# A change to a kernel

A Trainium2 kernel in raw Bass. Each change is traced through the code before it is run; then its result is given, and at the end why.

## The inputs

From the reference program:

~~~python
D_MODEL = 1024
BATCH = 1
SEQ = 256
DEPTH = 1
GDN_HEADS = 8
GDN_DK = 128
GDN_DV = 128
GDN_CONV = 4
GDN_CHUNK = 64
NSA_HEADS = 8
NSA_GROUPS = 2
NSA_DH = 128
CMP_BLOCK = 32
CMP_STRIDE = 16
CMP_HIDDEN = 256
SEL_BLOCK = 64
SEL_TOPN = 16
WINDOW = 512
NSA_Q_BLOCK = 32
FORCE_BONUS = 1000.0
REL_BUCKETS = 32
REL_MAX_DIST = 1024
FFN_HIDDEN = ((8 * D_MODEL + 3 * 256 - 1) // (3 * 256)) * 256
NORM_EPS = 1e-6
GDN_QK_W = GDN_HEADS * GDN_DK
GDN_V_W = GDN_HEADS * GDN_DV
NSA_W = NSA_HEADS * NSA_DH
NSA_KV_W = NSA_GROUPS * NSA_DH
IN_SPLITS = (GDN_QK_W, GDN_QK_W, GDN_V_W, GDN_V_W, GDN_HEADS, GDN_HEADS,
             NSA_W, 6 * NSA_KV_W, 3 * NSA_HEADS, 2 * D_MODEL)
IN_WIDTH = sum(IN_SPLITS)
kernel_name = "hybrid_gdn_nsa_gated_merge_swiglu"
_drawn_inputs = setup_inputs
def setup_inputs(seed: int = 0) -> dict:
    key = jax.random.key(seed)
    ks = jax.random.split(key, 21)
    L = DEPTH
    f32 = jnp.float32
    def nrm(k, shape, scale):
        return jax.random.normal(k, shape, f32) * scale
    dt = jnp.exp(jax.random.uniform(ks[5], (L, GDN_HEADS), f32, math.log(1e-3), math.log(1e-1)))
    return {
        "x": nrm(ks[0], (BATCH, SEQ, D_MODEL), 1.0),
        "norm1_w": 1.0 + nrm(ks[1], (L, D_MODEL), 0.02),
        "w_in": nrm(ks[2], (L, D_MODEL, IN_WIDTH), D_MODEL ** -0.5),
        "conv_w": nrm(ks[3], (L, GDN_CONV, 2 * GDN_QK_W + GDN_V_W), GDN_CONV ** -0.5),
        "a_log": jnp.log(jax.random.uniform(ks[4], (L, GDN_HEADS), f32, 1.0, 16.0)),
        "dt_bias": dt + jnp.log(-jnp.expm1(-dt)),
        "gdn_norm_w": 1.0 + nrm(ks[6], (L, GDN_DV), 0.02),
        "cmp_pe": nrm(ks[7], (L, 2, CMP_BLOCK, NSA_DH), 0.02),
        "cmp_w1": nrm(ks[8], (L, 2, CMP_BLOCK * NSA_DH, CMP_HIDDEN), (CMP_BLOCK * NSA_DH) ** -0.5),
        "cmp_w2": nrm(ks[9], (L, 2, CMP_HIDDEN, NSA_DH), CMP_HIDDEN ** -0.5),
        "q_norm_w": 1.0 + nrm(ks[10], (L, NSA_DH), 0.02),
        "k_norm_w": 1.0 + nrm(ks[11], (L, 3, NSA_DH), 0.02),
        "rel_bias": nrm(ks[12], (REL_BUCKETS, NSA_HEADS), 0.5),
        "w_proj_a": nrm(ks[13], (L, GDN_V_W, D_MODEL), GDN_V_W ** -0.5),
        "w_proj_b": nrm(ks[14], (L, NSA_W, D_MODEL), NSA_W ** -0.5),
        "w_out": nrm(ks[15], (L, D_MODEL, D_MODEL), D_MODEL ** -0.5),
        "norm2_w": 1.0 + nrm(ks[16], (L, D_MODEL), 0.02),
        "w_gate": nrm(ks[17], (L, D_MODEL, FFN_HIDDEN), D_MODEL ** -0.5),
        "w_up": nrm(ks[18], (L, D_MODEL, FFN_HIDDEN), D_MODEL ** -0.5),
        "w_down": nrm(ks[19], (L, FFN_HIDDEN, D_MODEL), FFN_HIDDEN ** -0.5),
    }
def setup_inputs(seed=0):
    import zlib
    import numpy as np
    out = dict(_drawn_inputs(seed))
    spreads = {}
    factors = {'norm1_w': 4.28,
     'gdn_norm_w': 8.0,
     'cmp_pe': 43.521,
     'q_norm_w': 8.0,
     'k_norm_w': 8.0,
     'norm2_w': 13.517,
     'rel_bias': 4.98}
    for name, (base, spread) in spreads.items():
        noise = np.random.default_rng([zlib.crc32(name.encode()), seed]).standard_normal(out[name].shape)
        drawn = base * np.exp(spread * noise) if base else spread * noise
        out[name] = jnp.asarray(drawn.astype(out[name].dtype))
    for name, factor in factors.items():
        out[name] = (out[name] * factor).astype(out[name].dtype)
    return out
~~~

## The kernel

This version passes the check below. Parts that the changes do not touch are left out, as marked.

~~~python
import math
from contextlib import ExitStack
import concourse.bass as bass
import numpy as np
from concourse import mybir
D_MODEL, SEQ = 1024, 256
HEADS, DH = 8, 128
GROUPS = 2
CMP_BLOCK, CMP_STRIDE, CMP_HIDDEN = 32, 16, 256
NCMP = SEQ // CMP_STRIDE - CMP_BLOCK // CMP_STRIDE + 1
CONV = 4
REL_BUCKETS, REL_MAX_DIST = 32, 1024
FFN = ((8 * D_MODEL + 3 * 256 - 1) // (3 * 256)) * 256
EPS = 1e-6
P = 128
TT = SEQ // P
KT = D_MODEL // P
CW = 256
LEVELS = int(math.log2(P))
NEG = -1e30
GQ, GK, GV, GZ = (i * D_MODEL for i in range(4))
GA = 4 * D_MODEL
NQ = GA + 2 * HEADS
NKV = NQ + D_MODEL
KV_W = GROUPS * DH
NGATE = NKV + 6 * KV_W
MGATE = NGATE + 3 * HEADS
NSMALL = 2 * HEADS + 3 * HEADS
ROW_N1, ROW_N2, ROW_GDN, ROW_QN, ROW_KN, ROW_PE = 0, KT, 2 * KT, 2 * KT + 1, 2 * KT + 2, 2 * KT + 5
NROWS = ROW_PE + 2 * CMP_BLOCK
def weight_chunks():
    out = [("gk", i) for i in range(4)] + [("gq", i) for i in range(4)] + [("gv", i) for i in range(4)]
    out += [("kc", 0), ("vc", 0)] + [("cmpk", i) for i in range(4)] + [("nq", i) for i in range(4)]
    out += [("ks", 0)] + [("cmpv", i) for i in range(4)] + [("vs", 0), ("kw", 0), ("vw", 0)] + [("gz", i) for i in range(4)]
    out += [("mga", 0), ("mga", 1), ("pa", 0), ("mga", 2), ("pa", 1), ("mga", 3), ("pa", 2), ("pa", 3)]
    for i in range(4):
        out += [("mgb", i), ("pb", i)]
    out += [("wo", i) for i in range(4)]
    nf = FFN // P
    for j in range(nf // 2):
        out += [("gu", 2 * j), ("gu", 2 * j + 1)]
        if j >= 1:
            out += [("dn", j - 1)]
    out += [("dn", nf // 2 - 1)]
    return out
CHUNKS = weight_chunks()
AT = {k: n for n, k in enumerate(CHUNKS)}
TOKEN_MAJOR = ("ks", "vs", "kw", "vw", "wo")
NO_BANK = ("cmpk", "cmpv", "dn")
COPIED = ("gk", "gq", "gv", "nq", "ks", "vs", "kw", "vw", "kc", "vc")
UNSPLIT = ("cmpk", "cmpv")
BANK_USE, COPY_NO = {}, {}
for _n, (_k, _i) in enumerate(CHUNKS):
    if _k not in NO_BANK:
        BANK_USE[_n] = len(BANK_USE)
    if _k in COPIED:
        COPY_NO[_n] = len(COPY_NO)
BANK_USER = {u: n for n, u in BANK_USE.items()}
SPLIT = [n for n, (k, _) in enumerate(CHUNKS) if k not in UNSPLIT]
SPLIT_NO = {n: s for s, n in enumerate(SPLIT)}
LAST_OF_KIND = (("pb", 3), ("wo", 3))
SUB = 16
NSUB = P // SUB
FIRST_LEVEL = int(math.log2(SUB))
STAGES = ["row", "kt", "vt", "knT", "gram", "kq", "m1t", "at"]
BEFORE_SOLVE, SOLVE_AFTER, SOLVE_GAP = len(STAGES), 5, 13
# ... lines 67 to 69 left out
NB = 4
GRING = 3
def stage_use(name, b):
    return NB * STAGES.index(name) + b
FIRST_STAGE_SLOT = AT["gv", 3] + 1
UNITS = [(h, t) for h in range(HEADS) for t in range(TT)]
FIRST_UNIT_SLOT = AT["gz", 1]
def slot_stages(n, half):
    if (n, half) == (AT["mga", 0], 1):
        return ["ot"]
    i = 2 * (n - FIRST_STAGE_SLOT) + half
    if BEFORE_SOLVE <= i < BEFORE_SOLVE + SOLVE_GAP:
        return []
    i -= SOLVE_GAP if i >= BEFORE_SOLVE else 0
    return [STAGES[i]] if 0 <= i < len(STAGES) - 1 else []
def slot_solves(n, half):
    return 2 * (n - FIRST_STAGE_SLOT) + half == BEFORE_SOLVE + SOLVE_AFTER
W2_K, TURN_KC, LOGITS_C, TURN_PC, W2_V, TURN_KS, TURN_KW = 0, 1, 2, 3, 7, 8, 9
MISC_SLOTS = {W2_K: (AT["nq", 1], 0), TURN_KC: (AT["nq", 2], 0), LOGITS_C: (AT["cmpv", 1], 1),
# ... lines 89 to 91 left out
def slot_misc(n, half):
    return [m for m, where in MISC_SLOTS.items() if where == (n, half)]
def slot_units(n, half):
    i = 2 * (n - FIRST_UNIT_SLOT) + half
    return [i] if 0 <= i < len(UNITS) + 3 else []
def hybrid_block(nc, x, norm1_w, w_in, conv_w, a_log, dt_bias, gdn_norm_w, cmp_pe, cmp_w1, cmp_w2,
# ... lines 98 to 100 left out
    ALU, ACT, AX = mybir.AluOpType, mybir.ActivationFunctionType, mybir.AxisListType
    ctx = ExitStack()
    with ctx:
        KB = 1024
        base = 16512
        cursor = [base]
        def at(name, addr, shape, dt=f32):
            return nc.alloc_sbuf_tensor_at(name, shape, dt, offset=addr)
        def take(nbytes):
            a = cursor[0]
            cursor[0] += (nbytes + 31) // 32 * 32
            return a
        def own(name, shape, dt=f32):
            n = int(np.prod(shape[1:])) * (1 if dt == u8 else 4)
            return at(name, take(n), shape, dt)
        NRAW, NSPL = 3, 2
        raw = [own(f"raw{i}", [P, KT, CW]) for i in range(NRAW)]
        w_hi = [own(f"w_hi{i}", [P, KT, CW], f32r) for i in range(NSPL)]
        w_lo = [own(f"w_lo{i}", [P, KT, CW], f32r) for i in range(NSPL)]
        h_hi, h_lo = own("h_hi", [P, KT, SEQ], f32r), own("h_lo", [P, KT, SEQ], f32r)
        yb_at = take(16 * KB)
        yb_hi, yb_lo = at("yb_hi", yb_at, [P, KT, SEQ], f32r), at("yb_lo", yb_at + 8 * KB, [P, KT, SEQ], f32r)
        cmp_raw = at("cmp_raw", yb_at, [P, 2, GROUPS, SEQ])
        flat = at("flat", yb_at + 4 * KB, [P, CMP_BLOCK, 32])
        sel4 = at("sel4", yb_at + 8 * KB, [P, 32])
        key_tok = at("key_tok", yb_at + 12 * KB, [P, 2, 4, DH])
        pcT = at("pcT", yb_at, [NCMP, 16, P])
        arena = take(72 * KB)
        def ar(i, name, shape=(P, 16, P), dt=f32, off=0):
            return at(name, arena + i * 8 * KB + off, list(shape), dt)
        kT, qT, vT, kn, ET, AXb, ATb, Db, DTb = (ar(i, n) for i, n in enumerate(
            ["kT", "qT", "vT", "kn", "ET", "AXb", "ATb", "Db", "DTb"]))
        x_sb = ar(0, "x_sb", (P, TT, D_MODEL))
        xn_sb = ar(1, "xn_sb", (P, TT, D_MODEL))
        cin = [ar(5, f"cin{i}", (P, 2, SEQ + 8), off=i * 2112) for i in range(2)]
        cacc = [ar(6, f"cacc{i}", (P, 2, SEQ), off=i * 2 * KB) for i in range(2)]
        cth = [ar(6, f"cth{i}", (P, 2, SEQ), off=(2 + i) * 2 * KB) for i in range(2)]
        csq = [ar(7, f"csq{i}", (P, 2, SEQ), off=i * 2 * KB) for i in range(2)]
        ya_hi, ya_lo = ar(5, "ya_hi", (P, KT, SEQ), f32r), ar(6, "ya_lo", (P, KT, SEQ), f32r)
        mix = ar(7, "mix", (P, KT, SEQ))
        mix_hi, mix_lo = ar(3, "mix_hi", (P, KT, SEQ), f32r), ar(4, "mix_lo", (P, KT, SEQ), f32r)
        x1 = ar(0, "x1", (P, TT, D_MODEL))
        x1n = ar(1, "x1n", (P, TT, D_MODEL))
        sg = [ar(2, f"sg{i}", (P, SEQ), off=i * KB) for i in range(2)]
        gu = [ar(2, f"gu{i}", (P, SEQ), off=(2 + i) * KB) for i in range(2)]
        g_hi = [ar(8, f"g_hi{i}", (P, SEQ), f32r, off=i * KB) for i in range(4)]
        g_lo = [ar(8, f"g_lo{i}", (P, SEQ), f32r, off=(4 + i) * KB) for i in range(4)]
        out_sb = ar(1, "out_sb", (P, TT, D_MODEL))
        pmix = ar(8, "pmix", (P, 2, SEQ))
        z_at = cursor[0]
        zsT = own("zsT", [P, HEADS, SEQ])
        cmp2 = at("cmp2", z_at, [P, 2, 2, DH])
        kc = at("kc", z_at + 2 * KB, [NCMP, GROUPS, DH])
        pc = at("pc", z_at + 3 * KB, [P, HEADS, TT, NCMP])
        pcm = at("pcm", z_at + 4 * KB, [P, HEADS, TT])
        pcs = at("pcs", z_at + 4 * KB + 64, [P, HEADS, TT])
        sub_m = at("sub_m", z_at + 5 * KB, [P, SUB * SUB])
        sub_t = at("sub_t", z_at + 6 * KB, [P, SUB * SUB])
        sub_tt = at("sub_tt", z_at + 7 * KB, [P, SUB * SUB])
        nqT = own("nqT", [P, HEADS, SEQ])
        bias_up = at("bias_up", cursor[0] - 8 * KB, [P, HEADS, SEQ])
        bias_g = own("bias_g", [P, HEADS, SEQ])
        ksT, kwT = own("ksT", [P, GROUPS, SEQ]), own("kwT", [P, GROUPS, SEQ])
# ... lines 164 to 205 left out
        ps = [ctx.enter_context(nc.psum_tensor(f"ps{i}", [P, 512], f32)) for i in range(8)]
# ... lines 207 to 209 left out
        def sem(name):
            return ctx.enter_context(nc.semaphore(name))
        raw_in = [sem(f"raw_in{i}") for i in range(NRAW)]
        hi_done, lo_done = sem("hi_done"), sem("lo_done")
        half_done = sem("half_done")
# ... lines 215 to 223 left out
        tr_ready, h_hi_done, h_lo_done = sem("tr_ready"), sem("h_hi_done"), sem("h_lo_done")
# ... lines 225 to 229 left out
        et_ready, kf_ready, ss_ready, on_ready = (sem(n) for n in (
            "et_ready", "kf_ready", "ss_ready", "on_ready"))
        sub_out, sub_in, solved, sub_back, diag_in = (sem(n) for n in (
            "sub_out", "sub_in", "solved", "sub_back", "diag_in"))
        small_raw, small_mm = sem("small_raw"), sem("small_mm")
        o_ready, of_ready, zt, zs_done = sem("o_ready"), sem("of_ready"), sem("zt"), sem("zs_done")
        nq_sq = sem("nq_sq")
        key_in, key_n = sem("key_in"), sem("key_n")
        flat_done = sem("flat_done")
        m_pe, m_out = sem("m_pe"), sem("m_out")
        hid_raw, hid_mm, hid_th, hid_done, pc_s, pc_e = (sem(n) for n in ("hid_raw", "hid_mm", "hid_th", "hid_done", "pc_s", "pc_e"))
        l_mm, s_done, e_done, p_done, t_mm, t_out, v_mm, v_out = (sem(n) for n in (
            "l_mm", "s_done", "e_done", "p_done", "t_mm", "t_out", "v_mm", "v_out"))
        ya_hi_done, ya_lo_done, yb_hi_done, yb_lo_done = (sem(n) for n in ("ya_hi_done", "ya_lo_done", "yb_hi_done", "yb_lo_done"))
        mg_done, pa_done, pb_read, mix_done, mix_hi_done, mix_lo_done = (sem(n) for n in (
            "mg_done", "pa_done", "pb_read", "mix_done", "mix_hi_done", "mix_lo_done"))
        x1_done, sg_done, gu_done, g_hi_done, g_lo_done, fin = (sem(n) for n in (
            "x1_done", "sg_done", "gu_done", "g_hi_done", "g_lo_done", "fin"))
        def wait_bank(eng, n):
            if n not in BANK_USE or BANK_USE[n] < 2:
                return
            m = BANK_USER[BANK_USE[n] - 2]
            kind, i = CHUNKS[m]
            if kind in COPIED:
                eng.wait_ge(copied, COPY_NO[m] + 1)
            elif kind in ("mga", "mgb"):
                eng.wait_ge(mg_done, i + 1 + (4 if kind == "mgb" else 0))
            else:
                eng.wait_ge({"gz": zs_done, "pa": pa_done, "pb": pb_read, "wo": x1_done, "gu": gu_done}[kind], i + 1)
        def chunk_source(n):
            kind, i = CHUNKS[n]
            wide = lambda w, c: w.rearrange("(k p) n -> p k n", p=P)[:, :, c:c + CW]
            first = {"gk": GK, "gq": GQ, "gv": GV, "gz": GZ, "nq": NQ, "kc": NKV, "vc": NKV + KV_W, "ks": NKV + 2 * KV_W,
                     "vs": NKV + 3 * KV_W, "kw": NKV + 4 * KV_W, "vw": NKV + 5 * KV_W, "mga": MGATE, "mgb": MGATE + D_MODEL}
            if kind in first:
                return [(slice(0, CW), wide(w_in[0], first[kind] + i * CW))]
            if kind in ("pa", "pb", "wo"):
                return [(slice(0, CW), wide({"pa": w_proj_a, "pb": w_proj_b, "wo": w_out}[kind][0], i * CW))]
            if kind in ("cmpk", "cmpv"):
                w = cmp_w1[0, 0 if kind == "cmpk" else 1].rearrange("(j p) n -> p j n", p=P)
                return [(slice(0, CW), w[:, i * KT:(i + 1) * KT, :])]
            if kind == "gu":
                return [(slice(0, P), w_gate[0].rearrange("(k p) n -> p k n", p=P)[:, :, i * P:(i + 1) * P]),
                        (slice(P, CW), w_up[0].rearrange("(k p) n -> p k n", p=P)[:, :, i * P:(i + 1) * P])]
            return [(None, w_down[0].rearrange("(k p) n -> p k n", p=P)[:, 2 * i:2 * i + 2, :])]
        def tap(k, a, j):
            tile_no = {0: 8, 1: 0, 2: 16}[k // 4] + 2 * (k % 4) + a
            return cols_a[:, j * 24 + tile_no:j * 24 + tile_no + 1]
        def loads_before(n):
            return sum(len(chunk_source(m)) for m in range(n % NRAW, n + 1, NRAW))
        def wait_use(eng, name, b):
            u = stage_use(name, b)
            eng.wait_ge(g_out[u % GRING], u // GRING + 1)
        def level_columns(name):
            return {f"X{LEVELS - 1}": slice(0, P // 2), f"Z{LEVELS - 1}": slice(P // 2, P)}.get(name, slice(0, P))
        def problems(t, b):
            return t[:, 4 * b:4 * b + 4, :]
        def pcol(name, b):
            return col[name][:, 2 * b:2 * b + 2, :].rearrange("p h t -> p (h t)")
        def wide_col(name, b):
            return pcol(name, b).unsqueeze(2).to_broadcast([P, 4, P])
        block = ctx.enter_context(nc.Block())
        @block.sync
        def _(sp):
            sp.dma_start(x_sb[:], x[0].rearrange("(t p) d -> p t d", p=P)).then_inc(x_in, 16)
            sp.dma_start(ident[:], c_ident).then_inc(ident_in, 16)
            def load_chunk(n):
                if n >= NRAW:
                    m = n - NRAW
                    if m in SPLIT_NO:
                        sp.wait_ge(hi_done, SPLIT_NO[m] + 1)
                        sp.wait_ge(lo_done, SPLIT_NO[m] + 1)
                    else:
                        sp.wait_ge(half_done, 2 * m + 2)
                for where, src in chunk_source(n):
                    r = raw[n % NRAW]
                    dst = r[:, :, where] if where is not None else r[:].rearrange("p k c -> p (k c)").rearrange("p (k c) -> p k c", k=2)
                    sp.dma_start(dst, src).then_inc(raw_in[n % NRAW], 16)
# ... lines 308 to 311 left out
            for i in range(4):
                sp.wait_ge(fin, i + 1)
                t, c = i // 2, i % 2
                sp.dma_start(out[0].rearrange("(t p) d -> p t d", p=P)[:, t, c * 512:(c + 1) * 512],
# ... lines 316 to 364 left out
        def _(act):
            count = [0]
            def link(ins):
                count[0] += 1
                ins.then_inc(act_step, 1)
                act.wait_ge(act_step, count[0])
            act.dma_start(rows_a[:], conv_w[0].rearrange("j (c p) -> (j c) p", p=P)).then_inc(vec_in, 16)
            act.dma_start(rows_b[ROW_N1:ROW_N1 + KT, :], norm1_w[0].rearrange("(k p) -> k p", p=P)).then_inc(vec_in, 16)
            act.dma_start(rows_b[ROW_N2:ROW_N2 + KT, :], norm2_w[0].rearrange("(k p) -> k p", p=P)).then_inc(vec_in, 16)
            act.dma_start(rows_b[ROW_GDN:ROW_GDN + 1, :], gdn_norm_w).then_inc(vec_in, 16)
            act.dma_start(rows_b[ROW_QN:ROW_QN + 1, :], q_norm_w).then_inc(vec_in, 16)
# ... lines 376 to 382 left out
            def split_hi(n):
                if n not in SPLIT_NO:
                    return
                s = SPLIT_NO[n]
                act.wait_ge(raw_in[n % NRAW], 16 * loads_before(n))
                if s >= NSPL:
                    act.wait_ge(half_done, 2 * SPLIT[s - NSPL] + 2)
                nc.scalar.activation(w_hi[s % NSPL][:], raw[n % NRAW][:], ACT.Copy).then_inc(hi_done, 1)
            act.wait_ge(x_in, 16)
            for t in range(TT):
                nc.scalar.activation(xn_sb[:, t, :], x_sb[:, t, :], ACT.Square, accum_out=scol["x"][:, t:t + 1]).then_inc(xss, 1)
            split_hi(0)
            act.wait_ge(small_in, 32)
            nc.scalar.activation(wsm_hi[:], wsm[:], ACT.Copy).then_inc(pre_act, 1)
            for k in range(KT):
                act.wait_ge(tr_ready, k // 2 + 1)
                if k == 0:
                    act.wait_ge(pre_dve, 2)
                nc.scalar.activation(h_hi[:, k, :], ps[2 + k // 2][:, (k % 2) * SEQ:(k % 2 + 1) * SEQ], ACT.Copy,
                                     scale=cols_b[:, ROW_N1 + k:ROW_N1 + k + 1]).then_inc(h_hi_done, 1)
            act.wait_ge(pre_pe, 4)
            nc.scalar.activation(small_ch[:], ps[1][0:NSMALL, 0:SEQ], ACT.Copy).then_inc(small_raw, 1)
            def small_gates():
                act.wait_ge(cols_ready, 1)
                link(nc.scalar.activation(col["t0"][:], col["t0"][:], ACT.Exp))
                link(nc.scalar.activation(col["t0"][:], col["t0"][:], ACT.Ln, bias=ones[:, 0:1]))
                act.wait_ge(misc_in, 96)
                nc.scalar.activation(par[:, 0, :], par[:, 0, :], ACT.Exp)
                nc.scalar.activation(col["beta"][:], small[:, :, HEADS:2 * HEADS].rearrange("p t h -> p h t"), ACT.Tanh, scale=0.5)
                nc.scalar.activation(gates[:], small[:, :, 2 * HEADS:], ACT.Tanh, scale=0.5).then_inc(pre_act, 1)
            def decay_factors():
                act.wait_ge(cols_ready, 2)
                nc.scalar.activation(col["eg"][:], col["gc"][:], ACT.Exp)
                nc.scalar.activation(col["kf"][:], col["gl"][:], ACT.Exp).then_inc(pre_act, 1)
            def evacuate(n):
                kind, i = CHUNKS[n]
                if n not in BANK_USE:
                    return
                u = BANK_USE[n]
                bank = stream_ps[u % 2][:].rearrange("p (a c) -> p a c", a=2)
                act.wait_ge(half_done, 2 * n + 2)
                if kind in ("gk", "gq", "gv"):
                    k = {"gk": 0, "gq": 4, "gv": 8}[kind] + i
                    if k >= 2:
                        act.wait_ge(conv_done, k - 1)
                    else:
                        act.wait_ge(pre_dve, 1)
                    nc.scalar.activation(cin[k % 2][:, :, CONV - 1:CONV - 1 + SEQ], bank, ACT.Copy)
                    for a in range(2):
                        ins = nc.scalar.activation(cacc[k % 2][:, a, :], bank[:, a, :], ACT.Copy, scale=tap(k, a, CONV - 1))
                    ins.then_inc(copied, 1)
                elif kind == "gz":
                    if i == 0:
                        act.wait_ge(colsum, 12)
                    else:
                        act.wait_ge(zs_done, i)
                    nc.scalar.activation(gate_t[:], bank, ACT.Tanh, scale=0.5).then_inc(zt, 1)
                elif kind == "nq":
                    nc.scalar.activation(nqT[:, 2 * i:2 * i + 2, :], bank, ACT.Copy).then_inc(copied, 1)
                    act.wait_ge(copied, COPY_NO[n] + 1)
                    if i >= 1:
                        act.wait_ge(colsum, 8 + i)
                    nc.scalar.activation(nsq[:], nqT[:, 2 * i:2 * i + 2, :], ACT.Square).then_inc(nq_sq, 1)
                elif kind in ("ks", "kw"):
                    j = 0 if kind == "ks" else 1
                    nc.scalar.activation(key_tok[:, j, :, :].rearrange("p a d -> p (a d)"), stream_ps[u % 2][:], ACT.Copy).then_inc(copied, 1)
                    act.wait_ge(copied, COPY_NO[n] + 1)
                    for q in range(4):
                        nc.scalar.activation(sc[j][:].rearrange("p a c -> p (a c)")[:, q * DH:(q + 1) * DH], key_tok[:, j, q, :], ACT.Square,
                                             accum_out=ksum[:, 4 * j + q:4 * j + q + 1]).then_inc(key_in, 1)
                elif kind in ("vs", "vw"):
                    dst = vs if kind == "vs" else vw
                    nc.scalar.activation(dst[:].rearrange("p t g d -> p (t g d)"), stream_ps[u % 2][:], ACT.Copy).then_inc(copied, 1)
                elif kind in ("kc", "vc"):
                    j = 0 if kind == "kc" else 1
                    nc.scalar.activation(cmp_raw[:, j, :, :], bank, ACT.Copy).then_inc(copied, 1)
                elif kind in ("mga", "mgb"):
                    j = i + (4 if kind == "mgb" else 0)
                    if kind == "mga" and i != 1:
                        act.wait_ge(pa_done if i else zs_done, i - 1 if i else 4)
                    elif kind == "mgb":
                        act.wait_ge(pb_read if i >= 2 else pa_done, i - 1 if i >= 2 else 3 + i)
                    nc.scalar.activation(gates_t[i % 2][:], bank, ACT.Tanh, scale=0.5).then_inc(mg_done, 1)
                elif kind == "gu":
                    if i >= 2:
                        act.wait_ge(gu_done, i - 1)
                    nc.scalar.activation(sg[i % 2][:], bank[:, 0, :], ACT.Silu).then_inc(sg_done, 1)
            def evacuate_late(n):
                kind, i = CHUNKS[n]
                if kind == "wo":
                    act.wait_ge(x1_done, i + 1)
                    for t in range(TT):
                        c = slice(i * CW, (i + 1) * CW)
                        nc.scalar.activation(x1n[:, t, c], x1[:, t, c], ACT.Square, accum_out=xs[:, t, i:i + 1]).then_inc(xss, 1)
                elif kind == "pb":
                    act.wait_ge(mix_done, i + 1)
                    nc.scalar.activation(mix_hi[:, 2 * i:2 * i + 2, :], mix[:, 2 * i:2 * i + 2, :], ACT.Copy, scale=0.5).then_inc(mix_hi_done, 1)
                elif kind == "gu":
                    act.wait_ge(gu_done, i + 1)
                    if i >= 4:
                        act.wait_ge(half_done, 2 * AT["dn", (i - 4) // 2] + 1 + i % 2)
                    nc.scalar.activation(g_hi[i % 4][:], gu[i % 2][:], ACT.Copy).then_inc(g_hi_done, 1)
            def conv_step(k, part):
                if part == 0:
                    act.wait_ge(conv_acc, k + 1)
                    nc.scalar.activation(cth[k % 2][:], cacc[k % 2][:], ACT.Tanh, scale=0.5).then_inc(conv_th, 1)
                elif k < 8:
                    act.wait_ge(conv_done, k + 1)
                    if k >= 2:
                        act.wait_ge(colsum, k - 1)
                    src = (kT if k < 4 else qT)[:, 4 * (2 * (k % 4)) // 2:4 * (2 * (k % 4)) // 2 + 4, :]
                    nc.scalar.activation(csq[k % 2][:].rearrange("p a (t c) -> p (a t) c", t=TT), src, ACT.Square).then_inc(conv_sq, 1)
            def gdn(name):
                for b in range(NB):
# ... lines 497 to 502 left out
                    elif name in ("knT", "at") or name[0] in "XT":
                        dst = {"k": kT, "a": ATb, "X": AXb, "T": DTb}[name[0]]
                        act.wait_ge(g_mm, u + 1)
                        c = level_columns(name)
                        nc.scalar.activation(problems(dst, b)[:, :, c], b4[:, :, c], ACT.Copy).then_inc(done, 1)
                    elif name == "w0":
                        act.wait_ge(g_mm, u + 1)
                        link(nc.scalar.activation(problems(AXb, b)[:, 0:4:2, :], b4[:, 0:2, :], ACT.Copy))
                        nc.scalar.activation(problems(Db, b)[:, 1:4:2, :], b4[:, 2:4, :], ACT.Copy, scale=-1.0).then_inc(done, 1)
                    elif name == "v1":
                        act.wait_ge(g_mm, u + 1)
# ... lines 514 to 527 left out
            def misc(m):
# ... lines 529 to 534 left out
                elif m == TURN_KC:
                    act.wait_ge(m_pe, m + 1)
                    nc.scalar.activation(kcT[:, :, 0:NCMP], log_ps[:, 0:32].rearrange("p (g c) -> p g c", g=GROUPS)[:, :, 0:NCMP],
                                         ACT.Copy, scale=wk[:, 0:1]).then_inc(m_out, 1)
                elif m == W2_V:
                    act.wait_ge(m_pe, m + 1)
                    nc.scalar.activation(vc[:].rearrange("p g d -> p (g d)"), log_ps[0:NCMP, 0:GROUPS * DH], ACT.Copy).then_inc(m_out, 1)
                elif m == LOGITS_C:
                    act.wait_ge(pc_s, 1)
                    nc.scalar.activation(pc[:], pc[:], ACT.Exp).then_inc(pc_e, 1)
                elif m >= TURN_PC:
                    act.wait_ge(m_pe, m + 1)
                    q = 4 * (m - TURN_PC)
                    nc.scalar.activation(pcT[:, q:q + 4, :], log_ps[0:NCMP, :].rearrange("p (a c) -> p a c", a=4), ACT.Copy).then_inc(m_out, 1)
            def hidden(c):
                act.wait_ge(hid_mm, c + 1)
                nc.scalar.activation(hid[:, c, :, :].rearrange("p a m -> p (a m)"), ps[7][:, 0:64], ACT.Tanh, scale=0.5).then_inc(hid_th, 1)
            def unit(i):
# ... lines 553 to 560 left out
                if 2 <= i < len(UNITS) + 2:
# ... lines 562 to 566 left out
                    nb = 2 * (t + 1)
                    nc.scalar.activation(pt[j % 2][:, 0:nb, :], pt_ps[:].rearrange("p (a c) -> p a c", a=4)[:, 0:nb, :], ACT.Copy).then_inc(t_out, 1)
                if i >= 3:
                    j = i - 3
                    h, t = UNITS[j]
                    act.wait_ge(v_mm, j + 1)
                    nc.scalar.activation(nqT[:, h, t * P:(t + 1) * P], pv_ps[:, 0:P], ACT.Copy).then_inc(v_out, 1)
            def second_norm():
                for k in range(KT):
                    act.wait_ge(tr_ready, 4 + k // 2 + 1)
                    nc.scalar.activation(h_hi[:, k, :], ps[2 + k // 2][:, (k % 2) * SEQ:(k % 2 + 1) * SEQ], ACT.Copy,
                                         scale=cols_b[:, ROW_N2 + k:ROW_N2 + k + 1]).then_inc(h_hi_done, 1)
            for n in range(len(CHUNKS) + 1):
                kind, i = CHUNKS[n] if n < len(CHUNKS) else (None, 0)
# ... lines 581 to 602 left out
                if n == AT["mga", 1]:
                    act.wait_ge(zs_done, 4 + NB)
                    for b in range(NB):
                        nc.scalar.activation(ya_hi[:, 2 * b:2 * b + 2, :], zsT[:, 2 * b:2 * b + 2, :], ACT.Copy).then_inc(ya_hi_done, 1)
                for half in range(2):
                    for name in slot_stages(n, half):
                        gdn(name)
                    if n - 1 in (AT["cmpk", 3], AT["cmpv", 3]):
                        c = 0 if n - 1 == AT["cmpk", 3] else 1
                        if half == 0:
                            act.wait_ge(half_done, 2 * n)
                            nc.scalar.activation(hid_tok[:], ps[6][:, 0:CW], ACT.Copy).then_inc(hid_raw, 1)
                        else:
                            hidden(c)
# ... lines 617 to 623 left out
                if n == AT["mgb", 0]:
                    act.wait_ge(v_out, len(UNITS))
                    for b in range(NB):
                        nc.scalar.activation(yb_hi[:, 2 * b:2 * b + 2, :], nqT[:, 2 * b:2 * b + 2, :], ACT.Copy).then_inc(yb_hi_done, 1)
        @block.vector
        def _(dve):
            count = [0]
            def link(ins):
                count[0] += 1
                ins.then_inc(dve_step, 1)
                dve.wait_ge(dve_step, count[0])
            def split_lo(n):
                if n not in SPLIT_NO:
                    return
                s = SPLIT_NO[n]
                dve.wait_ge(raw_in[n % NRAW], 16 * loads_before(n))
                dve.wait_ge(hi_done, s + 1)
                nc.vector.tensor_tensor(w_lo[s % NSPL][:], raw[n % NRAW][:], w_hi[s % NSPL][:].bitcast(f32),
                                        ALU.subtract).then_inc(lo_done, 1)
            def rsqrt(y, xx, u, done=None):
                link(nc.vector.tensor_scalar(u.bitcast(i32), xx.bitcast(i32), 1, None, ALU.logical_shift_right))
                link(nc.vector.tensor_scalar(y.bitcast(i32), u.bitcast(i32), -1, 0x5F3759DF, ALU.mult, ALU.add))
                for k in range(3):
                    link(nc.vector.tensor_tensor(u, y, y, ALU.mult))
                    link(nc.vector.scalar_tensor_tensor(u, u, -0.5, xx, ALU.mult, ALU.mult))
                    last = nc.vector.scalar_tensor_tensor(y, u, 1.5, y, ALU.add, ALU.mult)
                    if done is None or k < 2:
                        link(last)
                    else:
                        last.then_inc(done, 1)
            def normalise(src, dst, norms_before):
                dve.wait_ge(xss, norms_before + TT)
                link(nc.vector.tensor_scalar(scol["x"][:, 2:4], scol["x"][:, 0:2], 1.0 / D_MODEL, EPS, ALU.mult, ALU.add))
                rsqrt(scol["x"][:, 4:6], scol["x"][:, 2:4], scol["x"][:, 6:8])
                for t in range(TT):
                    nc.vector.tensor_scalar(dst[:, t, :], src[:, t, :], scol["x"][:, 4 + t:5 + t], None, ALU.mult).then_inc(xn_done, 1)
            def h_low(before, row):
                for k in range(KT):
                    dve.wait_ge(h_hi_done, before + 2 * (k // 2) + 2)
                    nc.vector.scalar_tensor_tensor(h_lo[:, k, :], ps[2 + k // 2][:, (k % 2) * SEQ:(k % 2 + 1) * SEQ],
                                                   cols_b[:, row + k:row + k + 1], h_hi[:, k, :].bitcast(f32),
                                                   ALU.mult, ALU.subtract).then_inc(h_lo_done, 1)
            nc.vector.memset(cin[0][:, :, 0:3], 0.0)
            nc.vector.memset(cin[1][:, :, 0:3], 0.0).then_inc(pre_dve, 1)
# ... lines 668 to 696 left out
            def decay_factors():
                dve.wait_ge(pre_pe, 5)
                link(nc.vector.tensor_copy(col["gc"][:].rearrange("p h t -> p (h t)"), ps[7][:, 384:400]))
                nc.vector.tensor_tensor(col["gl"][:].rearrange("p h t -> p (h t)"), ps[7][:, 400:416],
                                        col["gc"][:].rearrange("p h t -> p (h t)"), ALU.subtract).then_inc(cols_ready, 1)
                dve.wait_ge(pre_act, 3)
                link(nc.vector.tensor_tensor(col["kf"][:, :, 1], col["beta"][:, :, 1], col["eg"][:, :, 1], ALU.mult))
# ... lines 704 to 718 left out
            def conv_finish(k):
                dve.wait_ge(conv_th, k + 1)
                dst = (kT, qT, vT)[k // 4][:, 4 * (k % 4):4 * (k % 4) + 4, :]
                v = lambda t: t[:].rearrange("p a (t c) -> p (a t) c", t=TT)
                nc.vector.scalar_tensor_tensor(dst, v(cth[k % 2]), 1.0, v(cacc[k % 2]), ALU.add, ALU.mult).then_inc(conv_done, 1)
            def inverse_norm(name, bank, scale, eps, after):
                f = lambda n: col[n][:].rearrange("p h t -> p (h t)")
                link(nc.vector.tensor_scalar(f("t1"), bank[:, 0:16], scale, eps, ALU.mult, ALU.add))
                rsqrt(f(name), f("t1"), f("t2"))
                return nc.vector.tensor_scalar(f(name), f(name), after, None, ALU.mult)
            def gdn(name):
                for b in range(NB):
# ... lines 731 to 774 left out
                    elif name == "ot":
                        dve.wait_ge(zs_done, 4)
                        z = zsT[:, 2 * b:2 * b + 2, :].rearrange("p h (t c) -> p (h t) c", t=TT)
                        nc.vector.scalar_tensor_tensor(z, b4, zw[:], z, ALU.mult, ALU.mult).then_inc(zs_done, 1)
            def solve_diagonal():
                view = lambda t, o, *dims: bass.AP(t[:].tensor, o, [[t.shape[1], P]] + [list(d) for d in dims])
# ... lines 781 to 809 left out
            def keys(j):
                dve.wait_ge(key_in, 4 * j + 4)
                link(nc.vector.tensor_scalar(kr[:, 4 * j:4 * j + 4], ksum[:, 4 * j:4 * j + 4], 1.0 / DH, EPS, ALU.mult, ALU.add))
                rsqrt(scol["c"][:, 4 * j:4 * j + 4], kr[:, 4 * j:4 * j + 4], scol["d"][:, 0:4])
                nc.vector.tensor_tensor(key_tok[:, j, :, :], key_tok[:, j, :, :],
                                        scol["c"][:, 4 * j:4 * j + 4].unsqueeze(2).to_broadcast([P, 4, DH]), ALU.mult).then_inc(key_n, 1)
            def flatten(c):
                dve.wait_ge(copied, COPY_NO[AT["kc" if c == 0 else "vc", 0]] + 1)
                if c == 1:
                    dve.wait_ge(half_done, 2 * AT["cmpk", 3] + 2)
                else:
                    link(nc.vector.tensor_reduce(sel4[:], ident[:].rearrange("p (a m) -> p m a", m=32), AX.X, ALU.add))
# ... lines 822 to 829 left out
            def hidden(c):
                dve.wait_ge(hid_th, c + 1)
                f = hid[:, c, :, :].rearrange("p a m -> p (a m)")
                link(nc.vector.scalar_tensor_tensor(f, f, 1.0, ps[7][:, 0:64], ALU.add, ALU.mult))
                nc.vector.tensor_scalar(hid[:, c, :, :], hid[:, c, :, :], 0.5, None, ALU.mult).then_inc(hid_done, 1)
# ... lines 835 to 878 left out
                    j = i - 1
                    h, t = UNITS[j]
                    w = P * (t + 1)
                    dve.wait_ge(e_done, 2 * j + 2)
                    c2 = slice(2 * (j % 3), 2 * (j % 3) + 2)
                    link(nc.vector.reciprocal(scol["fac"][:, c2], scol["se"][:, c2]))
                    link(nc.vector.tensor_tensor(scol["fac"][:, c2], scol["fac"][:, c2], gates[:, t, 3 * h + 1:3 * h + 3], ALU.mult))
                    for a in range(2):
                        nc.vector.tensor_scalar(sc[j % 3][:, a, 0:w], sc[j % 3][:, a, 0:w], scol["fac"][:, 2 * (j % 3) + a:2 * (j % 3) + a + 1],
                                                None, ALU.mult).then_inc(p_done, 1)
            def evacuate(n):
                kind, i = CHUNKS[n]
                if n not in BANK_USE:
                    return
                u = BANK_USE[n]
                bank = stream_ps[u % 2][:].rearrange("p (a c) -> p a c", a=2)
                if kind == "gz":
                    dve.wait_ge(zt, i + 1)
                    nc.vector.scalar_tensor_tensor(zsT[:, 2 * i:2 * i + 2, :], gate_t[:], 1.0, bank, ALU.add, ALU.mult).then_inc(zs_done, 1)
                elif kind == "pa":
                    dve.wait_ge(mg_done, i + 1)
                    dve.wait_ge(half_done, 2 * n + 2)
                    nc.vector.scalar_tensor_tensor(mix[:, 2 * i:2 * i + 2, :], gates_t[i % 2][:], 1.0, bank, ALU.add, ALU.mult).then_inc(pa_done, 1)
                elif kind == "pb":
                    dve.wait_ge(mg_done, 4 + i + 1)
                    dve.wait_ge(half_done, 2 * n + 2)
                    nc.vector.scalar_tensor_tensor(pmix[:], gates_t[i % 2][:], 1.0, bank, ALU.add, ALU.mult).then_inc(pb_read, 1)
                elif kind == "wo":
                    dve.wait_ge(half_done, 2 * n + 2)
                    dve.wait_ge(xres_in, 16)
                    nc.vector.tensor_tensor(x1[:, :, i * CW:(i + 1) * CW], x1[:, :, i * CW:(i + 1) * CW], bank, ALU.add).then_inc(x1_done, 1)
                elif kind == "gu":
                    dve.wait_ge(sg_done, i + 1)
                    if i >= 2:
                        dve.wait_ge(g_hi_done, i - 1)
                    nc.vector.tensor_tensor(gu[i % 2][:], sg[i % 2][:], bank[:, 1, :], ALU.mult).then_inc(gu_done, 1)
            def evacuate_late(n):
                kind, i = CHUNKS[n]
                if kind == "pb":
                    dve.wait_ge(pb_read, i + 1)
                    nc.vector.tensor_tensor(mix[:, 2 * i:2 * i + 2, :], mix[:, 2 * i:2 * i + 2, :], pmix[:], ALU.add).then_inc(mix_done, 1)
                    dve.wait_ge(mix_hi_done, i + 1)
                    nc.vector.scalar_tensor_tensor(mix_lo[:, 2 * i:2 * i + 2, :], mix[:, 2 * i:2 * i + 2, :], 0.5,
                                                   mix_hi[:, 2 * i:2 * i + 2, :].bitcast(f32), ALU.mult, ALU.subtract).then_inc(mix_lo_done, 1)
                elif kind == "gu":
                    dve.wait_ge(g_hi_done, i + 1)
                    nc.vector.tensor_tensor(g_lo[i % 4][:], gu[i % 2][:], g_hi[i % 4][:].bitcast(f32), ALU.subtract).then_inc(g_lo_done, 1)
            for n in range(len(CHUNKS) + 1):
                kind, _ = CHUNKS[n] if n < len(CHUNKS) else (None, 0)
                if n == 0:
                    split_lo(1)
# ... lines 930 to 997 left out
            for i in range(4):
                dve.wait_ge(half_done, 2 * len(CHUNKS))
                t, c = i // 2, i % 2
                nc.vector.tensor_tensor(out_sb[:, t, c * 512:(c + 1) * 512], x1[:, t, c * 512:(c + 1) * 512], ps[4 + i][:], ALU.add).then_inc(fin, 1)
        @block.tensor
        def _(pe):
            def three(pairs, bank, lhs, rhs, start, stop):
                (lh, ll), (rh, rl) = pairs
                pe.matmul(bank, lhs(lh), rhs(rh), start=start, stop=False)
                pe.matmul(bank, lhs(lh), rhs(rl), start=False, stop=False)
                return pe.matmul(bank, lhs(ll), rhs(rh), start=False, stop=stop)
            def transpose(o, i, n=P):
                return pe.transpose(o, i, ident[0:n, 0:n])
            def to_channels(src, before):
                pe.wait_ge(xn_done, before)
                for k in range(KT):
                    for t in range(TT):
                        o = (k % 2) * SEQ + t * P
                        last = transpose(ps[2 + k // 2][:, o:o + P], src[:, t, k * P:(k + 1) * P])
                    if k % 2:
                        last.then_inc(tr_ready, 1)
# ... lines 1019 to 1027 left out
            for k in range(KT):
                pe.wait_ge(h_hi_done, k + 1)
                pe.wait_ge(h_lo_done, k + 1)
                last = three(((wsm_hi, wsm_lo), (h_hi, h_lo)), ps[1][0:NSMALL, 0:SEQ],
                             lambda a: a[:, k, :], lambda a: a[:, k, :], k == 0, k == KT - 1)
            last.then_inc(pre_pe, 1)
            def decay_columns():
                pe.wait_ge(const_in, 32)
                pe.wait_ge(pre_dve, 5)
                pe.wait_ge(ones_set, 2)
                for t in range(TT):
                    pe.matmul(ps[7][:, 384 + t:400:2], upper[:], col["g"][:, :, t], start=True, stop=True)
                    last = pe.matmul(ps[7][:, 400 + t:416:2], ones_sq[:], col["g"][:, :, t], start=True, stop=True)
                last.then_inc(pre_pe, 1)
            def half_chunk(n, half):
# ... lines 1043 to 1061 left out
                if kind in ("cmpk", "cmpv"):
                    c = 0 if kind == "cmpk" else 1
                    if i == 0 and half == 0:
# ... lines 1065 to 1067 left out
                        else:
                            pe.wait_ge(rq_ready, 1)
                    for j in range(half * KT // 2, (half + 1) * KT // 2):
                        g = 32 * (j % 4)
                        last = pe.matmul(ps[6][g:g + 32, 0:CW], flat[:, i * KT + j, :], raw[n % NRAW][:, j, :],
                                         start=(i == 0 and j < 4), stop=(i == 3 and j >= 4))
                elif kind == "dn":
                    h2, l2 = (w[:].rearrange("p k c -> p (k c)").rearrange("p (k c) -> p k c", k=2) for w in (hi, lo))
                    tile_no = 2 * i + half
                    pe.wait_ge(g_hi_done, tile_no + 1)
                    pe.wait_ge(g_lo_done, tile_no + 1)
                    gh, gl = g_hi[tile_no % 4], g_lo[tile_no % 4]
                    for t in range(TT):
                        for c in range(2):
                            last = three(((gh, gl), (h2, l2)), ps[4 + 2 * t + c][:],
                                         lambda a: a[:, t * P:(t + 1) * P], lambda a: a[:, half, c * 512:(c + 1) * 512],
                                         tile_no == 0, tile_no == FFN // P - 1)
                else:
                    bank = stream_ps[BANK_USE[n] % 2][:, half * SEQ:(half + 1) * SEQ]
                    for k in range(KT):
                        if n == AT["gu", 0] and half == 0:
                            pe.wait_ge(h_hi_done, KT + k + 1)
                            pe.wait_ge(h_lo_done, KT + k + 1)
                        if split and i == 0 and half == 0 and k % 2 == 0:
                            for parts in split:
                                pe.wait_ge(parts, k // 2 + 1)
                        if kind in TOKEN_MAJOR:
                            last = three((acts, (hi, lo)), bank, lambda a: a[:, k, half * P:(half + 1) * P], lambda a: a[:, k, :],
                                         k == 0, k == KT - 1)
                        else:
                            last = three(((hi, lo), acts), bank, lambda a: a[:, k, half * P:(half + 1) * P], lambda a: a[:, k, :],
                                         k == 0, k == KT - 1)
                return last
            def column_sums(sq, bank, first, is_ready, value):
                pe.wait_ge(is_ready, value)
                for a in range(2):
                    for t in range(TT):
                        last = pe.matmul(bank[:, first + 2 * a + t:first + 2 * a + t + 1], sq[:, a, t * P:(t + 1) * P], ones[:, 0:1],
                                         start=True, stop=True)
                last.then_inc(colsum, 1)
            def gdn(name):
                for b in range(NB):
                    u = stage_use(name, b)
                    if name == "ot" and b == GRING:
                        pe.wait_ge(zs_done, 4 + 1)
                    elif u >= GRING:
                        pe.wait_ge(g_out[u % GRING], u // GRING)
# ... lines 1115 to 1256 left out
            for n in range(len(CHUNKS)):
                kind, _ = CHUNKS[n]
                for half in range(2):
                    last = half_chunk(n, half)
                    last.then_inc(half_done, 1)
                    if n == 0 and half == 0:
                        pe.wait_ge(small_raw, 1)
# ... lines 1264 to 1319 left out
INS = ["x", "norm1_w", "w_in", "conv_w", "a_log", "dt_bias", "gdn_norm_w", "cmp_pe", "cmp_w1", "cmp_w2", "q_norm_w", "k_norm_w",
       "rel_bias", "w_proj_a", "w_proj_b", "w_out", "norm2_w", "w_gate", "w_up", "w_down"]
def kernel(**inputs):
# ... lines 1323 to 1327 left out
    args = [nc.dram_tensor("in_" + n, a.shape, mybir.dt.from_np(a.dtype), kind="ExternalInput").ap() for n, a in arrays.items()]
    scratch = nc.dram_tensor("bias_rows", [HEADS, 384], mybir.dt.float32, kind="Internal").ap()
    subs = [nc.dram_tensor(n, [P, SUB * SUB], mybir.dt.float32, kind="Internal").ap() for n in ("sub_a", "sub_d", "sub_dt")]
    out = nc.dram_tensor("out_0", [1, SEQ, D_MODEL], mybir.dt.float32, kind="ExternalOutput").ap()
# ... lines 1332 to 1335 left out
~~~

## The check

Each version is built for the chip and then run in the instruction-level simulator with its race detector on. The run must end, and the outputs must be finite and agree with the reference within bounds. A version can fail by a data race, a semaphore race, a deadlock, NaN or inf, wrong values, a read of memory that it has not written, or a refusal by the build. The simulator fills memory that was never written with NaN and refuses most reads of bytes that still belong to an earlier tile.

## Change 1, to the kernel above

~~~diff
--- before.py
+++ after.py
@@ -46,7 +46,7 @@
 CHUNKS = weight_chunks()
 AT = {k: n for n, k in enumerate(CHUNKS)}
 TOKEN_MAJOR = ("ks", "vs", "kw", "vw", "wo")
-NO_BANK = ("cmpk", "cmpv", "dn")
+NO_BANK = ("cmpk", "cmpv", "dn", "gu")
 COPIED = ("gk", "gq", "gv", "nq", "ks", "vs", "kw", "vw", "kc", "vc")
 UNSPLIT = ("cmpk", "cmpv")
 BANK_USE, COPY_NO = {}, {}
@@ -117,7 +117,8 @@
         raw = [own(f"raw{i}", [P, KT, CW]) for i in range(NRAW)]
         w_hi = [own(f"w_hi{i}", [P, KT, CW], f32r) for i in range(NSPL)]
         w_lo = [own(f"w_lo{i}", [P, KT, CW], f32r) for i in range(NSPL)]
-        h_hi, h_lo = own("h_hi", [P, KT, SEQ], f32r), own("h_lo", [P, KT, SEQ], f32r)
+        h_both = own("h_both", [P, 2, KT, SEQ], f32r)
+        h_hi, h_lo = h_both[:, 0], h_both[:, 1]
         yb_at = take(16 * KB)
         yb_hi, yb_lo = at("yb_hi", yb_at, [P, KT, SEQ], f32r), at("yb_lo", yb_at + 8 * KB, [P, KT, SEQ], f32r)
         cmp_raw = at("cmp_raw", yb_at, [P, 2, GROUPS, SEQ])
@@ -143,6 +144,8 @@
         x1n = ar(1, "x1n", (P, TT, D_MODEL))
         sg = [ar(2, f"sg{i}", (P, SEQ), off=i * KB) for i in range(2)]
         gu = [ar(2, f"gu{i}", (P, SEQ), off=(2 + i) * KB) for i in range(2)]
+        gsum = [ar(2, f"gsum{i}", (P, SEQ), off=(4 + i) * KB) for i in range(2)]
+        usum = [ar(2, f"usum{i}", (P, SEQ), off=(6 + i) * KB) for i in range(2)]
         g_hi = [ar(8, f"g_hi{i}", (P, SEQ), f32r, off=i * KB) for i in range(4)]
         g_lo = [ar(8, f"g_lo{i}", (P, SEQ), f32r, off=(4 + i) * KB) for i in range(4)]
         out_sb = ar(1, "out_sb", (P, TT, D_MODEL))
@@ -243,9 +246,16 @@
         ya_hi_done, ya_lo_done, yb_hi_done, yb_lo_done = (sem(n) for n in ("ya_hi_done", "ya_lo_done", "yb_hi_done", "yb_lo_done"))
         mg_done, pa_done, pb_read, mix_done, mix_hi_done, mix_lo_done = (sem(n) for n in (
             "mg_done", "pa_done", "pb_read", "mix_done", "mix_hi_done", "mix_lo_done"))
-        x1_done, sg_done, gu_done, g_hi_done, g_lo_done, fin = (sem(n) for n in (
-            "x1_done", "sg_done", "gu_done", "g_hi_done", "g_lo_done", "fin"))
+        gside, uside = sem("gside"), sem("uside")
+        x1_done, gsum_done, usum_done, sg_done, gu_done, g_hi_done, g_lo_done, fin = (sem(n) for n in (
+            "x1_done", "gsum_done", "usum_done", "sg_done", "gu_done", "g_hi_done", "g_lo_done", "fin"))
         def wait_bank(eng, n):
+            kind, i = CHUNKS[n]
+            if kind == "gu":
+                if i == 0:
+                    eng.wait_ge(x1_done, 4)
+                elif i >= 2:
+                    eng.wait_ge(usum_done, i - 1)
             if n not in BANK_USE or BANK_USE[n] < 2:
                 return
             m = BANK_USER[BANK_USE[n] - 2]
@@ -255,7 +265,7 @@
             elif kind in ("mga", "mgb"):
                 eng.wait_ge(mg_done, i + 1 + (4 if kind == "mgb" else 0))
             else:
-                eng.wait_ge({"gz": zs_done, "pa": pa_done, "pb": pb_read, "wo": x1_done, "gu": gu_done}[kind], i + 1)
+                eng.wait_ge({"gz": zs_done, "pa": pa_done, "pb": pb_read, "wo": x1_done}[kind], i + 1)
         def chunk_source(n):
             kind, i = CHUNKS[n]
             wide = lambda w, c: w.rearrange("(k p) n -> p k n", p=P)[:, :, c:c + CW]
@@ -416,6 +426,14 @@
                 nc.scalar.activation(col["kf"][:], col["gl"][:], ACT.Exp).then_inc(pre_act, 1)
             def evacuate(n):
                 kind, i = CHUNKS[n]
+                if kind == "gu":
+                    for half, (part, copied_one) in enumerate(((gsum, gside), (usum, uside))):
+                        act.wait_ge(half_done, 2 * n + 1 + half)
+                        if i >= 2:
+                            act.wait_ge(gu_done, i - 1)
+                        nc.scalar.activation(part[i % 2][:], ps[2 * (i % 2) + half][:, SEQ:], ACT.Copy).then_inc(copied_one, 1)
+                    act.wait_ge(gsum_done, i + 1)
+                    nc.scalar.activation(sg[i % 2][:], gsum[i % 2][:], ACT.Silu).then_inc(sg_done, 1)
                 if n not in BANK_USE:
                     return
                 u = BANK_USE[n]
@@ -463,10 +481,6 @@
                     elif kind == "mgb":
                         act.wait_ge(pb_read if i >= 2 else pa_done, i - 1 if i >= 2 else 3 + i)
                     nc.scalar.activation(gates_t[i % 2][:], bank, ACT.Tanh, scale=0.5).then_inc(mg_done, 1)
-                elif kind == "gu":
-                    if i >= 2:
-                        act.wait_ge(gu_done, i - 1)
-                    nc.scalar.activation(sg[i % 2][:], bank[:, 0, :], ACT.Silu).then_inc(sg_done, 1)
             def evacuate_late(n):
                 kind, i = CHUNKS[n]
                 if kind == "wo":
@@ -888,6 +902,16 @@
                                                 None, ALU.mult).then_inc(p_done, 1)
             def evacuate(n):
                 kind, i = CHUNKS[n]
+                if kind == "gu":
+                    dve.wait_ge(gside, i + 1)
+                    nc.vector.tensor_tensor(gsum[i % 2][:], gsum[i % 2][:], ps[2 * (i % 2)][:, 0:SEQ], ALU.add).then_inc(gsum_done, 1)
+                    dve.wait_ge(uside, i + 1)
+                    nc.vector.tensor_tensor(usum[i % 2][:], usum[i % 2][:], ps[2 * (i % 2) + 1][:, 0:SEQ], ALU.add).then_inc(usum_done, 1)
+                    dve.wait_ge(usum_done, i + 1)
+                    dve.wait_ge(sg_done, i + 1)
+                    if i >= 2:
+                        dve.wait_ge(g_hi_done, i - 1)
+                    nc.vector.tensor_tensor(gu[i % 2][:], sg[i % 2][:], usum[i % 2][:], ALU.mult).then_inc(gu_done, 1)
                 if n not in BANK_USE:
                     return
                 u = BANK_USE[n]
@@ -907,11 +931,6 @@
                     dve.wait_ge(half_done, 2 * n + 2)
                     dve.wait_ge(xres_in, 16)
                     nc.vector.tensor_tensor(x1[:, :, i * CW:(i + 1) * CW], x1[:, :, i * CW:(i + 1) * CW], bank, ALU.add).then_inc(x1_done, 1)
-                elif kind == "gu":
-                    dve.wait_ge(sg_done, i + 1)
-                    if i >= 2:
-                        dve.wait_ge(g_hi_done, i - 1)
-                    nc.vector.tensor_tensor(gu[i % 2][:], sg[i % 2][:], bank[:, 1, :], ALU.mult).then_inc(gu_done, 1)
             def evacuate_late(n):
                 kind, i = CHUNKS[n]
                 if kind == "pb":
@@ -1082,12 +1101,21 @@
                             last = three(((gh, gl), (h2, l2)), ps[4 + 2 * t + c][:],
                                          lambda a: a[:, t * P:(t + 1) * P], lambda a: a[:, half, c * 512:(c + 1) * 512],
                                          tile_no == 0, tile_no == FFN // P - 1)
+                elif kind == "gu":
+                    bank = ps[2 * (i % 2) + half]
+                    for k in range(KT):
+                        if i == 0 and half == 0:
+                            pe.wait_ge(h_hi_done, KT + k + 1)
+                            pe.wait_ge(h_lo_done, KT + k + 1)
+                        cross = lambda stop: pe.matmul(bank[:], hi[:, k, half * P:(half + 1) * P], h_both[:, :, k, :], start=(k == 0), stop=stop)
+                        if k == 0:
+                            cross(False)
+                        last = pe.matmul(bank[:, 0:SEQ], lo[:, k, half * P:(half + 1) * P], h_hi[:, k, :], start=False, stop=False)
+                        if k > 0:
+                            last = cross(k == KT - 1)
                 else:
                     bank = stream_ps[BANK_USE[n] % 2][:, half * SEQ:(half + 1) * SEQ]
                     for k in range(KT):
-                        if n == AT["gu", 0] and half == 0:
-                            pe.wait_ge(h_hi_done, KT + k + 1)
-                            pe.wait_ge(h_lo_done, KT + k + 1)
                         if split and i == 0 and half == 0 and k % 2 == 0:
                             for parts in split:
                                 pe.wait_ge(parts, k // 2 + 1)
~~~

### Trace

1. Hunks in order.
 - `NO_BANK` gains `gu`, so `BANK_USE` loses the gu chunks.
 - `h_hi`, `h_lo` become views of one `h_both` [P,2,8,256].
 - `gsum`, `usum`: four 1 KiB tiles in arena slot 2, at 4 to 8 KiB.
 - Semaphores `gside`, `uside`, `gsum_done`, `usum_done` are added.
 - `wait_bank` gets a gu branch, and its last dictionary loses gu.
 - ACT `evacuate`: two PSUM copies, then Silu from `gsum`.
 - DVE `evacuate`: two adds, then the product.
 - PE: gu accumulates in `ps[2*(i%2)+half]`, with one 512-column matmul and one 256-column matmul per k; the h waits move there.

2. Does dropping gu disturb other bank numbers? In `weight_chunks` every gu follows `("wo", 3)`, and only dn is mixed in, which never had a bank. All earlier `BANK_USE` values stay. `BANK_USER` loses only its tail, so the dictionary entry for gu has no reader.

3. `h_both` takes 2·8·256·4 = 16384 bytes per partition, the same as two 8 KiB tiles, and hi comes first as before. `h_hi` is now an access pattern rather than a tensor. Printed uses are `h_hi[:, k, :]`, sometimes with `.bitcast(f32)`, and the lambdas `a[:, k, :]`, all of which slice a [P,8,256] pattern.

4. The wide matmul. `h_both[:, :, k, :]` is [128,2,256], steps 2048 and 1, all from dim 0's partitions; the output `bank[:]` is 512 fp32, one 2 KiB bank. The Trainium skill gives 128×512 as the moving limit and one bank as the output limit, so both sit on the limit. Columns 0:256 receive hi·h_hi and 256:512 receive hi·h_lo. The operand has two free dims against the output's one, with equal counts; the printed lines show no rule against that.

5. Flags and sum. At k=0 `cross(False)` has start=True, overwriting all 512 columns; then lo·h_hi adds into 0:256 with start=False. At k=1 the order is lo, then cross with start=False. At k=7 lo comes first and cross has stop=True, and `last` is that matmul. Is any element accumulated before the clear? No: the k=0 cross goes first for that reason. Adding the two halves gives hi·h_hi + lo·h_hi + hi·h_lo, exactly the three products of `three`.

6. When are h values ready? At i=0, half=0, each k waits for `h_hi_done` and `h_lo_done` ≥ 8+k+1 before both matmuls, so cross finds both planes of that k written. Half 1 and later chunks follow on PE after the k=7 waits.

7. Banks at gu 0: `ps[0]`, `ps[1]`. `wait_bank` waits `x1_done` 4, all wo evacuations. The definition of `stream_ps` is left out, but wo's bank reads end either way. `second_norm` and `h_low` read `ps[2]` to `ps[5]`; gu 0 avoids these. gu 1 writes `ps[2]`, `ps[3]` with no bank wait. Could h reads still run there? gu 0 waited for both counts at 16, the last ACT and DVE reads, so they have finished. dn keeps `ps[4]` to `ps[7]`.

8. Reuse at gu 2: PE waits `usum_done` ≥ 1. DVE increments that after reading `ps[1]`, and its earlier `gsum` add has read `ps[0]`; VectorE is strict FIFO per the Trainium skill. The ACT reads precede through `gside` and `uside`. For gu 21 the wait is 20, meaning gu 19 has been read, the same pair `ps[2]`, `ps[3]`. Whether hidden lines of `half_chunk` call `wait_bank` for gu is not shown; the printed function has the gu branch ahead of its early return.

9. Collisions inside one chunk. ACT reads the half 0 bank after `half_done` 2n+1 while PE fills the other. ACT then reads the half 1 bank after 2n+2, while DVE may read the half 0 bank: different banks. DVE starts each bank only after ACT's increment for it. Each DVE add has a single PSUM operand, and writes go to SBUF.

10. SBUF hazards. Each add follows the ACT write through `gside`/`uside` i+1. Silu waits `gsum_done` i+1. The product waits `usum_done` i+1 and `sg_done` i+1. Refilling `gsum`/`usum` at i=2 waits `gu_done` 1: the i=0 product, which itself waited for Silu 0, so `gsum[0]`, `usum[0]` and `sg[0]` all have no pending reader. `gu[0]` at i=2 keeps the `g_hi_done` 1 wait. Each new semaphore has one producing engine and rises by one per trip to 22 (FFN = 2816, 22 tiles).

11. Arena slot 2, bytes 4096 to 8191: the visible older tenant is `vT`, a gdn operand, finished long before wo. Lines 164 to 205 are left out and could place another tile there; a tile of the attention or gate stages would be dead before `x1_done` 4. `x1` is slot 0, `x1n` and `out_sb` slot 1, `mix_hi` slot 3.

12. Deadlock: ACT now waits inside `evacuate` for DVE's `gsum_done`. Alone the chain is ACT copies, DVE gsum, ACT Silu, DVE product, with no circle, since DVE's two adds precede its `sg_done` wait. Could `split_lo` stand before DVE's evacuate while `split_hi` stands after ACT's? Then DVE would wait `hi_done` while ACT waits `gsum_done`. The slot loops that fix this order are left out, so no cycle is shown.

13. PE side of the same question: gu 2 needs `usum` of gu 0, which needs only the halves of gu 0. dn 0 comes after gu 3 and needs `g_hi`, `g_lo` of tiles 0 and 1, produced from `gu_done` 1 and 2. This runs forward.

14. No printed line gives a fault. The riskiest new access is gu 1 writing `ps[2]` without a bank wait, closed by `pe.wait_ge(h_lo_done, KT + k + 1)` at gu 0 with k=7. The remaining doubt lies in the unseen slot order (a hang) and, less, in the two-dimensional moving operand (a refusal). The forecast is that the version passes.

Verdict before the run: it passes the check (chance of passing: 82 in 100).

### Result

The version passed the check. It also gave the right result on a Trainium2 chip.

## Why change 1 passed

A near version read memory that it had not written, or went out of bounds:

~~~text
RuntimeError: Attempt to read data for sbuf tensor h_both_58 (id: 15) accessed memory that's potentially conflicting with
  - h_hi_56 (line 108, 
~~~

From that version to this one:

~~~diff
--- before.py
+++ after.py
@@ -118,7 +118,6 @@
         w_hi = [own(f"w_hi{i}", [P, KT, CW], f32r) for i in range(NSPL)]
         w_lo = [own(f"w_lo{i}", [P, KT, CW], f32r) for i in range(NSPL)]
-        h_at = cursor[0]
-        h_hi, h_lo = own("h_hi", [P, KT, SEQ], f32r), own("h_lo", [P, KT, SEQ], f32r)
-        h_both = at("h_both", h_at, [P, 2, KT, SEQ], f32r)
+        h_both = own("h_both", [P, 2, KT, SEQ], f32r)
+        h_hi, h_lo = h_both[:, 0], h_both[:, 1]
         yb_at = take(16 * KB)
         yb_hi, yb_lo = at("yb_hi", yb_at, [P, KT, SEQ], f32r), at("yb_lo", yb_at + 8 * KB, [P, KT, SEQ], f32r)
~~~

The change makes one wide matmul read the high and low parts of h together, through `h_both[:, :, k, :]`. The place where it could most easily have broken is the name under which those bytes are written.

In the near version `h_hi` and `h_lo` were tensors of their own, and `h_both` was a third tensor placed over them with `at("h_both", h_at, ...)`. ACT wrote through `h_hi` and DVE through `h_lo`, while nothing printed wrote through `h_both`. The message rejects a read of `h_both_58` as conflicting with `h_hi_56`. The reader is likely the wide matmul, whose instruction the message does not print. The rule comes from the message and the check's description: the simulator refuses most reads through one tensor of bytes that belong to another.

Here `h_hi, h_lo = h_both[:, 0], h_both[:, 1]` makes both names views of a single tensor, so writes and the wide read share one owner. The layout stays the same: 8192 bytes of high part, then 8192 of low part.

Other overlays such as `gsum` over the space of `vT` are written under their own name before being read. For the wide read of h, order is kept by `pe.wait_ge(h_hi_done, KT + k + 1)` and `pe.wait_ge(h_lo_done, KT + k + 1)`.

The near version on a chip: not run.

The trace in hindsight. Steps 5 to 10 and 13 carry the pass: flags, banks, counts to 22 and order all recount. Step 3 saw that `h_hi` is "now an access pattern rather than a tensor" but did not ask which tensor owns the bytes, the point on which the near version failed; step 14 named gu 1's write of `ps[2]` as riskiest instead. The result settles for this version the doubts of step 4 (the operand with two free dims builds), step 8 (whether unseen lines call `wait_bank`, as far as the run shows no race), step 11 (slot 2) and step 12 (no hang). Steps 7, 8, 11 and 12 rested partly on left-out lines.

To carry over. When a change reads two existing buffers as one operand, check that the wide name and the narrow names belong to one tensor, as views of it. A second tensor laid over the same addresses is, in most reads, refused by the simulator when read without having been written under its own name.
